# A change to a kernel

A Trainium2 kernel in raw Bass. Each change is traced through the code before it is run; then its result is given, and at the end why.

## The inputs

From the reference program:

~~~python
D_MODEL = 1024
BATCH = 1
SEQ = 2048
DEPTH = 1
CTX_LEN = 256
GRID_W = 64
D_MIX = D_MODEL
HEAD_DIM = 64
D_POOL = D_MIX // 4
D_RWKV = (D_MIX - D_POOL) // 2
D_HGRN = D_MIX - D_POOL - D_RWKV
POOL_WINDOWS = (2, 4, 8, 16)
N_POOL_GROUPS = len(POOL_WINDOWS)
POOL_GROUP = D_POOL // N_POOL_GROUPS
H_RWKV = D_RWKV // HEAD_DIM
H_HGRN = D_HGRN // HEAD_DIM
LORA_W = 64
LORA_A = 64
N_DIR = 2
HGRN_CHUNK = 32
D_RWKV_IN = 3 * D_RWKV + N_DIR * (LORA_W + LORA_A)
D_IN = D_POOL + D_RWKV_IN + 2 * D_HGRN + N_DIR * D_HGRN + D_MIX
ALPHA = float((2 * DEPTH) ** 0.25)
BETA = float((8 * DEPTH) ** -0.25)
LN_EPS = 1e-5
GN_EPS = 64e-5
RMS_EPS = 1e-6
DEPTH_2 = 2
INNER = D_MODEL
A_WIDTH = INNER // 2
B_WIDTH = INNER - A_WIDTH
B_HEADS = B_WIDTH // HEAD_DIM
B_KV_HEADS = B_HEADS // 4
KV_WIDTH = B_KV_HEADS * HEAD_DIM
CONV_WIDTH = 31
Q_BLOCK = 128
ROPE_THETA = 10000.0
C_WIDTH = INNER // 2
C_GROUPS = 4
C_GROUP_DIM = C_WIDTH // C_GROUPS
D_WIDTH = INNER - C_WIDTH
NA_ROWS = 8
def setup_inputs(seed=0):
    out = dict(first_inputs(seed))
    for name, value in second_inputs(seed + 1).items():
        if name != "x":
            out[name + "_2"] = value
    return out
def setup_inputs(seed=0):
    import zlib
    import numpy as np
    out = dict(_drawn_inputs(seed))
    spreads = {}
    factors = {'ctx': 3.826,
     'c_ctx': 3.764,
     'mod_b': 3.835,
     'pool_scale': 4.452,
     'rwkv_w_up': 3.406,
     'rwkv_a0': 8.0,
     'rwkv_gn_g': 7.727,
     'rwkv_gn_b': 8.0,
     'hgrn_norm_g': 7.279,
     'ln_b': 2.872,
     'ctx_2': 4.484,
     'ab_b_ada_2': 8.0,
     'ab_norm_g_2': 8.0,
     'ab_conv_b_2': 8.0,
     'ab_ln_g_2': 8.0,
     'ab_ln_b_2': 8.0,
     'ab_q_norm_g_2': 8.0,
     'ab_k_norm_g_2': 8.0,
     'cd_b_ada_2': 8.0,
     'cd_norm_g_2': 6.981,
     'cd_rpb_2': 8.0}
    for name, (base, spread) in spreads.items():
        noise = np.random.default_rng([zlib.crc32(name.encode()), seed]).standard_normal(out[name].shape)
        drawn = base * np.exp(spread * noise) if base else spread * noise
        out[name] = jnp.asarray(drawn.astype(out[name].dtype))
    for name, factor in factors.items():
        out[name] = (out[name] * factor).astype(out[name].dtype)
    return out
~~~

## The kernel

This version passes the check below. Parts that the changes do not touch are left out, as marked.

~~~python
from contextlib import ExitStack
import numpy as np
import concourse.bass as bass
from concourse import mybir
from concourse.alu_op_type import AluOpType as ALU
F32 = mybir.dt.float32
F32R = mybir.dt.float32r
ACT = mybir.ActivationFunctionType
AX = mybir.AxisListType.X
ds = bass.ds
P = 128
D = 1024
# ... lines 13 to 17 left out
HD = 64
# ... lines 19 to 39 left out
        self.per, self.base, self.n = per, self.done + i * per, 0
# ... lines 41 to 122 left out
    W = 2 * P
# ... lines 124 to 130 left out
    CHUNKS = chunks_lat + [(SEQ, CTX)]
# ... lines 132 to 466 left out
def norm_project(nc, name, x_lat, x_ctx, mod, gain, w, out, groups, ident, eps, later=(), conv=None, rwkv=None):
    NLAT, NCTX = SEQ // P, CTX // P
    TILES = [(x_lat, n, 0, n * P) for n in range(NLAT)] + [(x_ctx, n, 1, SEQ + n * P) for n in range(NCTX)]
    N = len(TILES)
    MC = 384
    PIECES = [(l, c * MC, MC) for l in range(2) for c in range(3 * D // MC)][:12] if later else []
    PIECES += [(2, c, min(MC, 3 * D - c)) for c in range(2 * D, 3 * D, MC)] if later else []
    NX = 3
    HK = KT // 2
    CHUNKS = [(c * NT, NT) for c in range(SEQ // NT)] + [(SEQ, CTX)]
    with ExitStack() as ctx:
# ... lines 478 to 505 left out
        with ExitStack() as ctx1:
# ... lines 507 to 526 left out
            ps = [ctx1.enter_context(nc.psum_tensor(f"{name}n_tr{u}", [P, KT, P], F32)) for u in range(2)]
            if later:
# ... lines 529 to 533 left out
                mp = [ctx1.enter_context(nc.psum_tensor(f"{name}n_mod{u}", [P, NT], F32)) for u in range(2)]
# ... lines 535 to 544 left out
            with nc.Block() as block:
# ... lines 546 to 592 left out
                def _(pe):
                    def piece(q):
# ... lines 595 to 597 left out
                        for x in (2 * q, 2 * q + 1):
# ... lines 599 to 602 left out
                            mm.then_inc(mw_free, 1)
                    def early(j):
# ... lines 605 to 612 left out
                        for k in range(h * KT // SHARES, (h + 1) * KT // SHARES):
                            mm = split_product(nc, e_ps[e][c % 2][:, 0:cnt], [a[:, k, :] for a in w_part[e]],
                                               [a[:, k, t0:t0 + cnt] for a in hT], k == 0, k == KT - 1)
                        if h == SHARES - 1:
                            mm.then_inc(e_full[e], 1)
# ... lines 618 to 637 left out
                def _(act):
# ... lines 639 to 651 left out
                    def load_x(t):
                        src, n, _, _ = TILES[t]
                        act.wait_ge(xn_full, t - NX + 1)
                        act.dma_start(x[t % NX][:], src[n * P:(n + 1) * P, :]).then_inc(x_full[t % NX], 16)
# ... lines 656 to 700 left out
                    if later:
                        early_store((N - LAG - 4) // 4)
                        for c in range((N - LAG - 4 + 3) // 4, PER_TILE):
                            early_out(c)
                            if c == PER_TILE - 1:
                                act.wait_ge(w_full[1], 16)
                                nc.scalar.copy(w_part[0][0][:], w_next).then_inc(w_high, 1)
                            early_store(c)
                        act.wait_ge(e_out[0], 16 * PER_TILE)
                    else:
                        for c in range((N - LAG - 2 + 3) // 4, PER_TILE):
                            early_out(c)
                            if c == PER_TILE - 1:
                                act.wait_ge(w_full[0], 32)
                                nc.scalar.copy(w_part[0][0][:], w_sb[0][:]).then_inc(w_high, 1)
# ... lines 716 to 719 left out
                def _(pool):
# ... lines 721 to 731 left out
                    for t in range(N):
                        to = slice(TILES[t][3], TILES[t][3] + P)
# ... lines 734 to 737 left out
                        split_high(nc.gpsimd, hT[0][:, :, to], hf[t % 2][:]).then_inc(high_ready, 1)
                        pool.wait_ge(high_ready, t + 1)
                        split_low(nc.gpsimd, hT[1][:, :, to], hf[t % 2][:], hT[0][:, :, to]).then_inc(split, 1)
# ... lines 741 to 745 left out
                def _(dve):
# ... lines 747 to 772 left out
                    def biased(q):
                        dve.wait_ge(mw_free, 2 * (q + 1))
                        dve.wait_ge(bias_in[q % 3], (q // 3 + 1) * 16)
                        rows = mo[q % 3][:, 0:PIECES[q][2]]
                        for part in QUARTERS[0:3]:
                            link(nc.vector.tensor_tensor(rows, mp[q % 2][part, 0:PIECES[q][2]], rows, ALU.add))
                        nc.vector.tensor_tensor(rows, mp[q % 2][QUARTERS[3], 0:PIECES[q][2]], rows, ALU.add).then_inc(mo_full, 1)
# ... lines 780 to 786 left out
                    def half(t):
# ... lines 788 to 842 left out
        if conv:
            conv_w, conv_b, conv_out = conv
            K, R, HALF = conv_w.shape[0], conv_w.shape[0] // 2, SEQ // 2
            PARTS = [[(0, HALF, 0, HALF + R, R, 0)], [(HALF, HALF, HALF - R, SEQ, 0, 0), (SEQ, CTX, SEQ, CTX, R, HALF + 2 * R)]]
            SPAN = [HALF, HALF + 2 * R + CTX]
            PADS = [[(0, R)], [(HALF + R, HALF + 3 * R), (HALF + 3 * R + CTX, HALF + 4 * R + CTX)]]
            GROUPS = [(t, half) for t in range(4) for half in range(2)]
# ... lines 850 to 855 left out
            wt, cb = s.sb("wt", [P, 4, K]), s.sb("cb", [P, 4])
# ... lines 857 to 861 left out
        with nc.Block() as block:
            @block.sync
            def _(sp):
                def load_group(i):
                    t, half = GROUPS[i]
# ... lines 867 to 872 left out
                    for _, _, lo, hi, at, base in PARTS[half]:
                        n = hi - lo if base == 0 else hi
                        sp.dma_start(cu[i % 2][:, base + at:base + at + n], out[t * P:(t + 1) * P, lo:lo + n]).then_inc(val_in[i % 2], 16)
                        sp.dma_start(cg[:, base + at:base + at + n], out[(4 + t) * P:(5 + t) * P, lo:lo + n]).then_inc(gate_in, 16)
                def keep_taps(i):
                    t, half = GROUPS[i]
                    sp.wait_ge(tap_done, TAPS[i + 1])
                    for t0, n, _, _, _, base in PARTS[half]:
                        at = base
                        sp.dma_start(conv_out[t * P:(t + 1) * P, t0:t0 + n], cy[i % 2][:, at:at + n]).then_inc(conv_stored[i % 2], 16)
                for n in range(EARLY + 2, M):
# ... lines 884 to 886 left out
                    if conv and n == EARLY + 2:
                        for t in range(4):
                            sp.dma_start(wt[:, t, :], conv_w[:, t * P:(t + 1) * P].rearrange("k p -> p k"), allow_slow_non_contiguous=True).then_inc(taps_in, 16)
# ... lines 890 to 911 left out
            def _(pe):
                for n in range(EARLY, M):
                    pe.wait_ge(w_split, n + 1)
                    for c, (t0, cnt) in chunks(n):
                        if uses(n, c):
                            pe.wait_ge(b_free[c], uses(n, c))
                        for k in range(KT):
                            mm = split_product(nc, ps[c][:, 0:cnt], [a[:, k, :] for a in w_part[n % 2]], [a[:, k, t0:t0 + cnt] for a in hT],
                                               k == 0, k == KT - 1)
                        mm.then_inc(b_full[c], 1)
            def copy_out(eng, copy, n, mine):
                if n >= EARLY + 2:
                    eng.wait_ge(o_out[n % 2], (n - EARLY) // 2 * 16)
                for c, (t0, cnt) in chunks(n):
                    if c in mine:
                        eng.wait_ge(b_full[c], uses(n, c) + 1)
                        copy(o[n % 2][:, t0:t0 + cnt], ps[c][:, 0:cnt]).then_inc(b_free[c], 1)
            @block.vector
            def _(dve):
                def convolve(i):
                    t, half = GROUPS[i]
# ... lines 933 to 948 left out
                    for k in range(K):
                        src, dst = u[:, k:k + SPAN[half]], (cz if k % 2 else y)[:, 0:SPAN[half]]
# ... lines 951 to 955 left out
                        else:
                            dve.wait_ge(tap_done, TAPS[i] + k - 1)
                            x = nc.vector.scalar_tensor_tensor(dst, src, wt[:, t, k:k + 1], dst, ALU.mult, ALU.add)
# ... lines 959 to 963 left out
                    nc.vector.tensor_tensor(y[:, 0:SPAN[half]], y[:, 0:SPAN[half]], cz[:, 0:SPAN[half]], ALU.add).then_inc(tap_done, 1)
# ... lines 965 to 984 left out
            def _(act):
# ... lines 986 to 990 left out
                def cast_weights(n):
# ... lines 992 to 994 left out
                    nc.scalar.copy(w_part[n % 2][0][:], w_sb[n % 2][:]).then_inc(w_high, 1)
# ... lines 996 to 1010 left out
                for n in range(EARLY, 0 if conv else M):
                    copy_out(act, nc.scalar.copy, n, (1, 3))
# ... lines 1013 to 1020 left out
def out_project(nc, name, yT, zT, w, parts, kind, gain, bias):
    a = ALPHA if kind == "ln" else 1.0
    tiles = [(x_in, n, out, token0 + n * P, g) for g, (x_in, _, out, count, token0) in enumerate(parts) for n in range(count)]
    N = len(tiles)
    with ExitStack() as ctx:
# ... lines 1026 to 1050 left out
        rows = [(gate, gate_r[g]) for g, (_, gate, _, _, _) in enumerate(parts)]
        rows += [(gain, gain_r)] * (kind != "plain") + [(bias, bias_r)] * (kind == "ln")
        yv, zv, wv = (v.rearrange("(k p) t -> p k t", p=P) for v in (yT, zT, w))
        eps = 1e-5 if kind == "ln" else 1e-6
        with nc.Block() as block:
            @block.sync
            def _(sp):
                def load_yz(t):
                    cols = slice(tiles[t][3], tiles[t][3] + P)
# ... lines 1060 to 1072 left out
                for row, dst in rows:
# ... lines 1074 to 1083 left out
            def _(act):
# ... lines 1085 to 1088 left out
                for k in range(KT):
                    act.wait_ge(w_full[k], 16)
                    nc.scalar.copy(w_part[0][:, k, :], w_sb[:, k, :]).then_inc(w_high, 1)
# ... lines 1092 to 1105 left out
            def _(pe):
                def products(u, k):
                    for h in range(2):
                        mm = split_product(nc, ps[2 * u + h][:], [a[:, k, :] for a in m_part[u]],
                                           [a[:, k, h * NT:(h + 1) * NT] for a in w_part], k == 0, k == KT - 1)
                    return mm
                for u in range(2):
                    pe.wait_ge(m_split, u + 1)
                    for k in range(KT):
                        if u == 0:
                            pe.wait_ge(w_split, k + 1)
                        mm = products(u, k)
                    mm.then_inc(y_full, 1)
                with pe.Fori(0, N // 2 - 1) as i:
                    for u in range(2):
                        pe.wait_ge(m_split, i * 2 + u + 3)
                        pe.wait_ge(res_ready, i * 2 + u + 1)
                        for k in range(KT):
                            mm = products(u, k)
                        mm.then_inc(y_full, 1)
# ... lines 1126 to 1137 left out
            def _(dve):
# ... lines 1139 to 1144 left out
                def finish(t):
# ... lines 1146 to 1148 left out
                    for h in range(2):
                        c = slice(h * NT, (h + 1) * NT)
# ... lines 1151 to 1185 left out
                dve.wait_ge(rows_in, 16 * len(rows))
# ... lines 1187 to 1191 left out
class Pooling:
    ROWS, W = SEQ // HD, HD
# ... lines 1194 to 1221 left out
    def vector(self, dve):
        link = Chain(dve, self.chain)
        WP = self.W + 2 * POOL_PAD
        inner = slice(POOL_PAD, POOL_PAD + self.W)
        for u in self.u:
            for pad in (slice(0, POOL_PAD), slice(POOL_PAD + self.W, WP)):
                self.nc.vector.memset(u[:, :, pad], 0.0).then_inc(self.zeroed, 1)
        self.nc.vector.memset(self.wd[:], 0.0).then_inc(self.zeroed, 1)
        for t in range(2):
# ... lines 1231 to 1233 left out
            for dst, src, lo, hi, r in ((self.a1, self.u[t], 1, WP, (-1, 0)), (self.a2, self.a1, 2, WP - 1, (-1, 1)),
                                        (self.a4, self.a2, 4, WP - 3, (-2, 2)), (a8, self.a4, 8, WP - 7, (-4, 4)))[0:2 + 2 * t]:
                link(self.nc.vector.tensor_tensor(dst[:, :, lo:hi], src[:, :, lo + r[0]:hi + r[0]], src[:, :, lo + r[1]:hi + r[1]], ALU.add))
            for h, sums in enumerate(((self.a1, self.a2), (self.a4, a8))[t]):
                q = slice(h * HD, (h + 1) * HD)
                link(self.nc.vector.tensor_tensor(self.pooled[t][q], sums[q, :, inner],
                                                  self.cnt[q, t:t + 1, :].broadcast_to([HD, self.ROWS, self.W]), ALU.mult))
# ... lines 1241 to 1270 left out
def rwkv_scan(nc, R, E, masks, levels, eye, ident, YR):
    C = HD
    NG = MT_R
    NU = 2 * NG
    NCX, NLT = CTX // P, SEQ // P
    NS = NCX + NLT
    LV = 6
    NI = NG * (LV - 1)
    X_I, X_AL, X_RH, X_KB, X_V = 0, 1, 2, 3, 5
    K_AL, K_E, K_V, K_M, K_AT, K_S0, K_Z, K_W0 = 0, 1, 3, 5, 9, 10, 11, 12
    K_N = 13
    HEADS = [slice(h * HD, (h + 1) * HD) for h in range(2)]
    CHUNKS = [slice(c * C, (c + 1) * C) for c in range(2)]
    LANES = [(cp, h) for h in range(2) for cp in range(2)]
    FIRST_HALF, SECOND_HALF = 3 * NG, 3 * NG + 1
    FRONTS_AT = 3
    with ExitStack() as ctx:
        s = Scope(nc, ctx, "rsc")
        X = [[s.sb(f"X{b}{u}", [P, 6, P]) for u in range(NU)] for b in range(3)]
        XE = [s.sb(f"XE{b}", [P, 2, P]) for b in range(2)]
        TK = [[s.sb(f"TK{b}{g}", [P, K_N, 2, P]) for g in range(NG)] for b in range(2)]
        W = [[s.sb(f"W{b}{g}", [P, 2, 2, P]) for g in range(NG)] for b in range(2)]
        XA = [s.sb(f"XA{g}", [P, 2, 2, HD]) for g in range(NG)]
        PQ = [s.sb(f"PQ{g}", [P, 2, 2, 2, HD]) for g in range(NG)]
        GY = s.sb("GY", [P, NG, 8, HD])
        Y = [s.sb(f"Y{b}", [P, NG, 4, HD]) for b in range(2)]
        S = [s.sb(f"S{a}", [P, NG, 2, HD]) for a in range(2)]
        mk = s.sb("mk", [P, 2, 6, C])
        lv = s.sb("lv", [P, LV, 2, 2, P])
        ey = s.sb("ey", [P, P])
        idn = s.sb("idn", [P, P])
        e = s.sb("e", [P, NU, 2 * CH])
        inv = [ctx.enter_context(nc.psum_tensor(f"rsc_inv{x}", [P, 2, NT], F32)) for x in range(2)]
        db = ctx.enter_context(nc.psum_tensor("rsc_db", [P, 2, NT], F32))
        gram = ctx.enter_context(nc.psum_tensor("rsc_gram", [P, 2, NT], F32))
        const_in, zeroed = s.sem("const_in"), s.sem("zeroed")
        x_in = [s.sems(f"x_in{b}", NU) for b in range(3)]
        xe_ready, tl_full, tl_done, gram_full, m4_done, start_ready = (
            s.sem(n) for n in ("xe_ready", "tl_full", "tl_done", "gram_full", "m4_done", "start_ready"))
        z_full, z_taken, n_full, n_taken, w_ready = (s.sem(n) for n in ("z_full", "z_taken", "n_full", "n_taken", "w_ready"))
        x12_full, x12_ready, pq_full, pq_ready, gy_full, gy_ready = (
            s.sem(n) for n in ("x12_full", "x12_ready", "pq_full", "pq_ready", "gy_full", "gy_ready"))
        st_full, st_ready, y_full, y_ready, y_out = s.sem("st_full"), s.sem("st_ready"), s.sem("y_full"), s.sem("y_ready"), s.sems("y_out", 2)
        def item(i):
            n, j = divmod(i, NI)
            lev, g = divmod(j, NG)
            return n, lev + 1, g
        def taken(i):
            return i // NI * (NI - NG) + min(i % NI, NI - NG)
        def emitted(n):
            return max(0, n - NCX)
        def front_banks(f):
# ... lines 1323 to 1338 stand in the diff
        with nc.Block() as block:
            @block.sync
            def _(sp):
                def load(n, u):
                    m, d = divmod(u, 2)
                    x, b = X[n % 3][u], n % 3
                    if n < NCX:
# ... lines 1346 to 1357 stand in the diff
                    sp.dma_start(x[:, X_V, :], src[:, 4, :]).then_inc(x_in[b][u], 16)
                for u in range(2):
                    load(0, u)
                for dst, src in ((e, E), (ey, eye), (idn, ident), (mk, masks), (lv, levels)):
                    sp.dma_start(dst[:], src).then_inc(const_in, 16)
                for u in range(2, NU):
                    load(0, u)
                for n in range(1, 3):
                    for u in range(NU):
# ... lines 1367 to 1374 left out
                        sp.wait_ge(y_ready, 2 * emitted(n + 1))
                        for d in range(2):
                            tok = (n - NCX) * P if d == 0 else (NS - 1 - n) * P
                            sp.dma_start(YR[d, :, tok:tok + P].rearrange("(g p) t -> p g t", p=P),
                                         Y[n % 2][:, :, 2 * d:2 * d + 2, :].rearrange("p g c t -> p g (c t)")).then_inc(y_out[n % 2], 16)
                for b in range(2):
                    sp.wait_ge(y_out[b], 32 * len([n for n in range(NCX, NS) if n % 2 == b]))
            @block.gpsimd
            def _(pool):
# ... lines 1384 to 1390 stand in the diff
                    nc.gpsimd.tensor_tensor(x[:, X_I, :].rearrange("p (c t) -> p c t", c=2), ey[:].rearrange("p (c t) -> p c t", c=2),
                                            ends.unsqueeze(2).broadcast_to([P, 2, C]), ALU.mult)
                    nc.gpsimd.tensor_tensor(XE[u % 2][:], x[:, X_KB:X_KB + 2, :], ends.unsqueeze(2).broadcast_to([P, 2, P]), ALU.mult).then_inc(xe_ready, 1)
                def start_of(n, u):
# ... lines 1395 to 1401 stand in the diff
                for n in range(NS):
                    scaled(n, 0)
                    scaled(n, 1)
                    for u in range(NU):
                        start_of(n, u)
                        if u + 2 < NU:
                            scaled(n, u + 2)
            @block.tensor
            def _(pe):
                def mm(out, l, r, start=True, stop=True):
                    return nc.tensor.matmul(out, l, r, start=start, stop=stop)
                def turned(n, u):
                    f = n * NU + u
                    x, to = X[n % 3][u], front_banks(f)
                    pe.wait_ge(xe_ready, f + 1)
                    if f >= NU:
                        pe.wait_ge(m4_done, f)
                    elif f >= 4:
                        pe.wait_ge(m4_done, f - 1)
                    for j, src in enumerate((x[:, X_AL, :], XE[u % 2][:, 0, :], XE[u % 2][:, 1, :], x[:, X_V, :])):
                        t = nc.tensor.transpose(to[:, 0, j * P:(j + 1) * P], src, idn[:])
                    t.then_inc(tl_full, 1)
                def grams(n, u):
                    f = n * NU + u
# ... lines 1426 to 1438 stand in the diff
                    n, lev, g = item(i)
                    tk, wt, d = TK[n % 2][g], W[n % 2][g], inv[i % 2]
                    if lev == 1:
                        pe.wait_ge(start_ready, n * NU + 2 * g + 2)
                        pe.wait_ge(tl_done, n * NU + 2 * g + 2)
                    else:
                        pe.wait_ge(w_ready, i - NG + 1)
                    if i >= 2:
                        if item(i - 2)[1] == LV - 1:
                            pe.wait_ge(w_ready, i - 1)
                        else:
                            pe.wait_ge(n_taken, taken(i - 1))
                    for h in range(2):
# ... lines 1452 to 1463 stand in the diff
                    tk, wt, d = TK[n % 2][g], W[n % 2][g], inv[i % 2]
                    pe.wait_ge(z_taken, i + 1)
                    for h in range(2):
# ... lines 1467 to 1473 stand in the diff
                    pe.wait_ge(w_ready, n * NI + NI - NG + g + 1)
                    if g:
                        pe.wait_ge(gy_ready, n * NG + g)
                    elif n:
                        pe.wait_ge(st_ready, 2 * n)
                        if emitted(n):
                            pe.wait_ge(y_ready, 2 * emitted(n))
# ... lines 1481 to 1488 stand in the diff
                    pe.wait_ge(x12_ready, n * NG + g + 1)
                    for u in range(2):
                        for cp, h in LANES:
                            z = other(CHUNKS[cp])
                            last = mm(db[HEADS[h], cp, u * P:(u + 1) * P], XA[g][z, u, h, :], pair(tk, z, h, u, K_E + cp, K_M + 1 + 2 * cp))
                    last.then_inc(pq_full, 1)
                def gains(n, g):
                    tk = TK[n % 2][g]
                    pe.wait_ge(pq_ready, n * NG + g + 1)
                    for u in range(2):
                        for cp, h in LANES:
                            mm(db[HEADS[h], cp, u * P:u * P + HD], tk[:, K_E + cp, u, HEADS[h]], tk[:, K_V + cp, u, HEADS[h]])
                        for cp, h in LANES:
                            last = mm(db[HEADS[h], cp, u * P + HD:(u + 1) * P], tk[:, K_V + cp, u, HEADS[h]], tk[:, K_M + 1 + 2 * cp, u, HEADS[h]])
                    last.then_inc(gy_full, 1)
                def state(n, x):
# ... lines 1505 to 1510 left out
                    for g in range(NG):
                        for u in range(2):
                            cp = x if u == 0 else 1 - x
                            for q in HEADS:
                                at = g * P + u * HD
                                last = mm(db[q, 0, at:at + HD], PQ[g][q, u, cp, 0, :], S[x][q, g, u, :])
                    last.then_inc(st_full, 1)
# ... lines 1518 to 1521 left out
                    for g in range(NG):
                        for u in range(2):
                            cp = x if u == 0 else 1 - x
                            for q in HEADS:
                                at = g * P + u * HD
                                last = mm(db[q, 1, at:at + HD], S[x][q, g, u, :], PQ[g][q, u, cp, 1, :])
                    last.then_inc(y_full, 1)
# ... lines 1529 to 1550 left out
                            (turned, grams)[part](n + 1, u)
            @block.scalar
            def _(act):
                def turned(n, u):
                    f = n * NU + u
                    act.wait_ge(tl_full, f + 1)
                    tk, to = TK[n % 2][u // 2], front_banks(f)[:, 0, :].rearrange("p (a t) -> p a t", a=4)
                    nc.scalar.copy(tk[:, K_AL:K_V + 1, u % 2, :], to)
                    nc.scalar.copy(tk[CHUNKS[1], K_V + 1, u % 2, :], to[CHUNKS[1], 3, :]).then_inc(tl_done, 1)
                def asked(i):
# ... lines 1561 to 1568 stand in the diff
                    nc.scalar.mul(XA[g][:], made[:, :, :, 0, :], -1.0)
                    for cp, t in enumerate(CHUNKS):
                        z = other(t)
                        last = nc.scalar.mul(TK[n % 2][g][z, K_V + cp, :, :].rearrange("p u (h k) -> p u h k", h=2), made[z, :, :, 1, :], -1.0)
                    last.then_inc(x12_ready, 1)
                def gains(n, g):
                    act.wait_ge(gy_full, n * NG + g + 1)
                    nc.scalar.copy(GY[:, g, :, :].rearrange("p (c x) k -> p c (x k)", c=2), db[:, :, 0:2 * P]).then_inc(gy_ready, 1)
                act.wait_ge(const_in, 16 * 5)
                for u in range(NU):
# ... lines 1579 to 1588 left out
            def _(dve):
                def grams(n, u):
                    f = n * NU + u
                    dve.wait_ge(gram_full, f + 1)
                    dst = TK[n % 2][u // 2][:, K_M:K_M + 6, u % 2, :].rearrange("p a (h t) -> p h a t", h=2)
                    src = front_banks(f)[:, :, 0:6 * C].rearrange("p h (a t) -> p h a t", a=6)
                    nc.vector.tensor_tensor(dst, src, mk[:, u % 2, :, :].unsqueeze(1).broadcast_to([P, 2, 6, C]), ALU.mult).then_inc(m4_done, 1)
                def grown(i):
                    n, lev, g = item(i)
# ... lines 1598 to 1613 stand in the diff
                        src = db[:, :, u * P:(u + 1) * P].rearrange("p c (a t) -> p c a t", a=2)
                        plus = X[n % 3][2 * g + u][:, X_I:X_RH + 1:X_RH - X_I, :].rearrange("p a (c t) -> p c a t", c=2)
                        last = nc.vector.tensor_tensor(PQ[g][:, u, :, :, :], src, plus, ALU.add)
                    last.then_inc(pq_ready, 1)
                def state(n, x):
                    dve.wait_ge(st_full, 2 * n + x + 1)
                    dve.wait_ge(gy_ready, n * NG + NG)
                    sums, ys = (db[:, b, 0:NG * P].rearrange("p (g u k) -> p g u k", g=NG, u=2) for b in range(2))
                    gs = GY[:, :, 0::6, :] if x == 0 else GY[:, :, 4:1:-2, :]
# ... lines 1623 to 1628 left out
                    to = Y[n % 2][:, :, 0::3, :] if x == 0 else Y[n % 2][:, :, 1:3, :]
                    gy = GY[:, :, 1::6, :] if x == 0 else GY[:, :, 5:2:-2, :]
                    nc.vector.tensor_tensor(to, ys, gy, ALU.add).then_inc(y_ready, 1)
# ... lines 1632 to 1645 left out
def hgrn(nc, PT, q0, i0, z0, masks, ident, head_ones, YH):
    LV = 6
# ... lines 1648 to 1653 left out
    NU = NP * CH
    ORDER = ((0, 1), (1, 0))
    LEAD, NK = 3, 5
    PAIRS = LV // 2
    MC = 2 * PAIRS * HD
    REGIONS = (slice(0, HALF), slice(HALF, SEQ), slice(SEQ, T))
    BLOCKS = [T >> (j + 1) for j in range(LV - 1)]
    STARTS = [sum(BLOCKS[:j]) for j in range(LV)]
    with ExitStack() as ctx:
# ... lines 1663 to 1668 left out
        LVL = [s.sb(f"lv{u}", [P, LV, HALF]) for u in range(2)]
        mk, idn = s.sb("mk", [P, 2, MC]), s.sb("idn", [P, P])
        ones = s.sb("ones", [P, P])
        KI = [s.sb(f"KI{u}", [P, 3, P]) for u in range(NK)]
        PR = [s.sb(f"P{u}", [P, 2, MC]) for u in range(2)]
        S = [s.sb(f"S{u}", [P, HD]) for u in range(6)]
        Y = [s.sb(f"Y{u}", [P, HALF]) for u in range(2)]
        sc = [ctx.enter_context(nc.psum_tensor(f"hg_sc{u}", [P, 2, NT], F32)) for u in range(2)]
        yb = ctx.enter_context(nc.psum_tensor("hg_yb", [P, 2, NT], F32))
        tb = [ctx.enter_context(nc.psum_tensor(f"hg_tb{u}", [P, NT], F32)) for u in range(2)]
# ... lines 1679 to 1690 left out
        def region(d, w):
            return REGIONS[w] if w == 2 else slice(runs(d)[w], runs(d)[w] + HALF)
# ... lines 1693 to 1696 left out
        def factors(p, j, r):
# ... lines 1698 to 1700 left out
            return late.broadcast_to([P, n, 2 ** j]), early.broadcast_to([P, n, 2 ** j])
# ... lines 1702 to 1708 left out
        def side(a, j):
            x = (a + j) % 2
            return slice(x * HD, (x + 1) * HD)
        def spot(a, j):
            x = a * PAIRS + j // 2
            return slice(x * HD, (x + 1) * HD)
        with nc.Block() as block:
# ... lines 1716 to 1747 left out
            def _(act):
# ... lines 1749 to 1763 left out
                def level(p, w, j):
# ... lines 1765 to 1775 left out
                    nc.scalar.copy(early, keys).then_inc(k_level[w], 1)
                    act.wait_ge(q_step[w], (LV + 1) * p + j + 1)
                    nc.scalar.copy(late, asks).then_inc(q_level[w], 1)
                def turned(g):
# ... lines 1780 to 1783 left out
                    nc.scalar.copy(KI[g % NK][:].rearrange("p a t -> p (a t)"), tb[g % 2][:, 0:3 * P]).then_inc(t_evac, 1)
                def keep(g):
# ... lines 1786 to 1791 left out
                    nc.scalar.copy(Y[w][:, t:t + P].rearrange("p (a t) -> p a t", a=2), yb[:, :, 0:HD]).then_inc(y_kept, 1)
# ... lines 1793 to 1819 left out
            def _(dve):
# ... lines 1821 to 1859 left out
                def state(g, i):
                    p, n, m, d, c = unit(g)
                    at = 2 * c + ORDER[d][i]
                    dve.wait_ge(sc_prod, g + 1)
                    kv = sc[g % 2][:, ORDER[d][i], MC:MC + HD]
                    new = S[(2 * g + i + 1) % 6]
                    if n == 0 and i == 0:
                        dve.wait_ge(block_step, LV * (p + 1))
                        x = nc.vector.tensor_copy(new[:], kv)
                    else:
                        dve.wait_ge(states, 2 * g + i)
                        x = nc.vector.scalar_tensor_tensor(new[:], S[(2 * g + i) % 6][:], ec[p % 2][:, at:at + 1], kv, ALU.mult, ALU.add)
                    x.then_inc(states, 1)
                def mask(g):
# ... lines 1874 to 1876 left out
                    pattern = mk[:, d:d + 1, :].broadcast_to([P, 2, MC])
# ... lines 1878 to 1886 left out
                def asks_times_keys(p, i):
                    m = PHASES[p][0]
                    t = slice(i * NT, (i + 1) * NT)
# ... lines 1890 to 1895 left out
                def times_v(p, i):
                    m = PHASES[p][0]
                    t = slice(i * NT, (i + 1) * NT)
# ... lines 1899 to 1953 left out
            def _(pe):
                def turn(g):
# ... lines 1956 to 1963 left out
                    for a in range(2):
                        chunk, ra = slice(c * P + a * HD, c * P + (a + 1) * HD), slice(a * HD, (a + 1) * HD)
                        nc.tensor.matmul(tb[g % 2][ra, 0:P], ke[p % 2][:, chunk], idn[:], start=True, stop=True)
                    for a in range(2):
                        chunk = slice(c * P + a * HD, c * P + (a + 1) * HD)
                        for x in range(2):
                            last = nc.tensor.matmul(tb[g % 2][x * HD:(x + 1) * HD, (1 + a) * P:(2 + a) * P], v[m % 2][:, chunk], idn[:], start=True, stop=True)
                    last.then_inc(t_prod, 1)
                def front(g):
# ... lines 1973 to 1977 left out
                    for a in range(2):
                        for h in range(2):
                            ra, rh = slice(a * HD, (a + 1) * HD), slice(h * HD, (h + 1) * HD)
                            last = nc.tensor.matmul(sc[g % 2][rh, a, MC:MC + HD], KI[g % NK][ra, 0, rh], KI[g % NK][ra, 1 + a, rh], start=True, stop=True)
                    if c < NLT:
# ... lines 1983 to 1986 left out
                        for j in range(LV):
                            for h in range(2):
                                for a in range(2):
# ... lines 1990 to 1992 left out
                                    last = nc.tensor.matmul(sc[g % 2][side(a, j), h, spot(a, j)], LVL[w][rh, j, tl], LVL[w][rh, j, tl], start=True, stop=True)
                    last.then_inc(sc_prod, 1)
# ... lines 1995 to 2010 left out
                def back(g):
                    p, n, m, d, c = unit(g)
                    pe.wait_ge(pr_ready, latents(g + 1))
                    for i in range(PAIRS):
                        for a in range(2):
                            for h in range(2):
                                rh = slice(h * HD, (h + 1) * HD)
                                last = nc.tensor.matmul(yb[rh, a, 0:HD], KI[g % NK][:, 1 + a, rh], PR[g % 2][:, h, spot(a, 2 * i)],
                                                        start=False, stop=(i + 1 == PAIRS))
                    last.then_inc(y_prod, 1)
                def same(p, i):
# ... lines 2022 to 2028 left out
                    for h in range(2):
                        rh = slice(h * HD, (h + 1) * HD)
                        last = nc.tensor.matmul(yb[rh, i % 2, :], ones[:, rh], k[p % 2][:, i * NT:(i + 1) * NT], start=True, stop=True)
                    last.then_inc(same_prod, 1)
# ... lines 2033 to 2048 left out
def head_norm(nc, name, items, mean_ones, gather, spread, rope=None, before=None, later=None):
    with ExitStack() as ctx:
        s = Scope(nc, ctx, name)
        WMAX = max(it["w"] for it in items)
        NI, SLOTS, W, NG = len(items), 3, SEQ // 8, 8
# ... lines 2054 to 2066 left out
        inv = [s.sb(f"inv{u}", [P, W]) for u in range(2)]
# ... lines 2068 to 2070 left out
        bank = [banks[0:4], banks[4:8]]
        first = before[0](nc, ctx, *before[1], banks[4:8])
        MC = 384
        PIECES = [c * MC for c in range(4, 3 * D // MC)] if later else []
# ... lines 2075 to 2083 left out
        sums, means, centered, squared, gathered, root, inverse = (
            s.sem(n) for n in ("sums", "means", "centered", "squared", "gathered", "root", "inverse"))
# ... lines 2086 to 2093 left out
        with nc.Block() as block:
            @block.sync
            def _(sp):
# ... lines 2097 to 2105 left out
                for dst, src in ((mo, mean_ones), (ga, gather), (sp_, spread)):
                    sp.dma_start(dst[:], src).then_inc(const_in, 16)
# ... lines 2108 to 2115 left out
                if rope:
                    for dst, src in ((cs[:, 0, :], rope[0]), (cs[:, 1, :], rope[1]), (sw[:], rope[2])):
                        sp.dma_start(dst, src).then_inc(const_in, 16)
# ... lines 2119 to 2147 left out
            def _(dve):
# ... lines 2149 to 2159 left out
                def invert(n):
                    dve.wait_ge(root, n + 1)
                    nc.vector.reciprocal(inv[n % 2][:], inv[n % 2][:]).then_inc(inverse, 1)
# ... lines 2163 to 2212 left out
            def _(pe):
# ... lines 2214 to 2251 left out
                for n in range(NI + 1):
# ... lines 2253 to 2261 left out
                    if 0 <= q < len(PIECES):
                        pe.wait_ge(act_ready, 1)
                        pe.wait_ge(mw_full[q], 32)
                        for k in range(KT):
                            mm = nc.tensor.matmul(mp[q][QUARTERS[k % 4], 0:MC], cond_act[:, k, :], mw[q][:, k, :], start=(k < 4), stop=(k >= KT - 4))
                        mm.then_inc(mod_sum, 1)
            @block.scalar
            def _(act):
# ... lines 2270 to 2274 left out
                for n, it in enumerate(items):
# ... lines 2276 to 2286 left out
                    nc.scalar.activation(inv[n % 2][:], bank[n % 2][0][:, 0:W], ACT.Sqrt, bias=ep[:, n:n + 1]).then_inc(root, 1)
class Conformer:
    CHUNKS = [(c * NT, NT) for c in range(4)] + [(SEQ, CTX)]
# ... lines 2290 to 2294 left out
        self.rows = yT[0:self.NTL * P, :].rearrange("(t p) n -> p t n", p=P)
        self.y = [s.sb(f"y{c}", [P, self.NTL, NT]) for c in range(len(self.CHUNKS))]
        self.sq = [s.sb(f"sq{u}", [P, self.NTL, NT]) for u in range(2)]
        self.inv = [s.sb(f"inv{u}", [P, NT]) for u in range(2)]
# ... lines 2299 to 2303 left out
    def loads(self, sp):
        sp.dma_start(self.mo[:], self.mean_ones).then_inc(self.mean_in, 16)
        for c, (t0, n) in enumerate(self.CHUNKS):
            sp.dma_start(self.y[c][:, :, 0:n], self.rows[:, :, t0:t0 + n]).then_inc(self.y_in[c], 16)
# ... lines 2308 to 2421 left out
def attention(nc, QK, VT, ident, tops, yT, row0):
    NK = T // P
    SC = HD ** -0.5
    BLOCKS = [(kv, pair, c * NT, NT, range(NK)) for kv in range(2) for pair in range(2) for c in range(SEQ // NT)]
# ... lines 2426 to 2429 left out
    TILES = [sum(len(x[4]) for x in BLOCKS[:b]) for b in range(NB + 1)]
# ... lines 2431 to 2441 left out
    NBUF = 5
    HIGH, LOW = (slice(0, HD), slice(HD, P)), (slice(HD, P), slice(0, HD))
# ... lines 2444 to 2462 left out
        idn, one = s.sb("idn", [P, P]), s.sb("one", [P, HD])
# ... lines 2464 to 3335 left out
    lv = np.zeros((P, 2, 7, P), f)
# ... lines 3337 to 3348 left out
        first, last = -small[:, 0].T, -small[:, 0]
# ... lines 3350 to 3355 left out
    inv = f(10000.0) ** (-np.arange(16, dtype=f) / f(16))
# ... lines 3357 to 3397 left out
~~~

## The check

Each version is built for the chip and then run in the instruction-level simulator with its race detector on. The run must end, and the outputs must be finite and agree with the reference within bounds. A version can fail by a data race, a semaphore race, a deadlock, NaN or inf, wrong values, a read of memory that it has not written, or a refusal by the build. The simulator fills memory that was never written with NaN and refuses most reads of bytes that still belong to an earlier tile. The race detector takes semaphore waits and drains, with what follows from them, as order. Queue order serves between TensorE's matmuls and transposes, except in the row-tile case below; on another engine it does not order a compute instruction's write after an earlier compute instruction's read, whatever the distance. It also counts as data races, when nothing orders them, two engines on one PSUM bank and 32-partition quadrant, reads included; two matmuls from different row tiles of one tiling mode into one bank and quadrant; and two Pool instructions in which different Q7 cores both read or both write the same 16 partitions, the cores being counted from each operand's start partition. A wait on an engine's compute instruction covers its earlier compute instructions. Most reads of SBUF or PSUM bytes last written under another tensor's name are refused, padding included.

## Change 1, to the kernel above

~~~diff
--- before.py
+++ after.py
@@ -1323,16 +1323,14 @@
             return (inv[0], inv[1], db, gram, db, gram)[f] if f < NU else gram
         def other(t):
             return slice(C, P) if t.start == 0 else slice(0, C)
-        def rows_of(u, t):
-            return other(t) if u == 0 else t
-        def pair(tk, rows, h, u, a, b, v=0):
+        def rows_of(t):
+            return other(t)
+        def pair(tk, rows, h, u, a, b):
             both = tk[rows, :, :, :].rearrange("p a u (h t) -> p (a u h) t", h=2)
-            x, y = 4 * a + 2 * u + h, 4 * b + 2 * (1 - u if v else u) + h
+            x, y = 4 * a + 2 * u + h, 4 * b + 2 * u + h
             return both[:, x:y + 1:y - x, :]
-        def alpha_rho(x, h, u, cp):
+        def alpha_rho(x, h, cp):
             flat = x[HEADS[h], :, :].rearrange("p a t -> p (a t)")
-            if u % 2:
-                return x[HEADS[h], X_AL:X_RH + 1, CHUNKS[cp]]
             if cp == 0:
                 return flat[:, X_AL * P + C:X_AL * P + 3 * C].rearrange("p (a t) -> p a t", a=2)
             return flat[:, X_AL * P:X_AL * P + 6 * C].rearrange("p (a t) -> p a t", a=2)[:, :, 0:C]
@@ -1346,12 +1344,9 @@
                         src = R[NS - 1 - n if d else NLT + n, m, d]
                     else:
                         src = R[NLT - 1 - (n - NCX) if d else n - NCX, m, d]
-                    if d:
-                        sp.dma_start(x[:, X_AL:X_RH + 1, :], src[:, 0:2, :]).then_inc(x_in[b][u], 16)
-                    else:
-                        sp.dma_start(x[:, X_RH, :], src[:, 1, :]).then_inc(x_in[b][u], 16)
-                        for t in CHUNKS:
-                            sp.dma_start(x[:, X_AL, other(t)], src[:, 0, t]).then_inc(x_in[b][u], 16)
+                    sp.dma_start(x[:, X_RH, :], src[:, 1, :]).then_inc(x_in[b][u], 16)
+                    for t in CHUNKS:
+                        sp.dma_start(x[:, X_AL, other(t)], src[:, 0, t]).then_inc(x_in[b][u], 16)
                     keys = x[:, X_KB:X_KB + 2, :].rearrange("p a (c t) -> p (a c) t", c=2)
                     sp.dma_start(keys[:, 1:3, :], src[:, 2, :].rearrange("p (c t) -> p c t", c=2)).then_inc(x_in[b][u], 16)
                     sp.dma_start(keys[:, 0:4:3, :], src[:, 3, :].rearrange("p (c t) -> p c t", c=2)).then_inc(x_in[b][u], 16)
@@ -1384,7 +1379,7 @@
                 def scaled(n, u):
                     f = n * NU + u
                     x = X[n % 3][u]
-                    pool.wait_ge(x_in[n % 3][u], (n // 3 + 1) * (96 if u % 2 == 0 else 64))
+                    pool.wait_ge(x_in[n % 3][u], (n // 3 + 1) * 96)
                     if f >= 2:
                         pool.wait_ge(tl_full, f - 1)
                     ends = e[:, u, 2 * n:2 * n + 2]
@@ -1395,7 +1390,7 @@
                     g, d = u // 2, u % 2
                     pool.wait_ge(m4_done, n * NU + u + 1)
                     tk = TK[n % 2][g]
-                    nc.gpsimd.tensor_tensor(W[n % 2][g][:, d, :, :], tk[:, K_S0:K_AT - 1:-1, d, :], ey[:].unsqueeze(1).broadcast_to([P, 2, P]),
+                    nc.gpsimd.tensor_tensor(W[n % 2][g][:, :, d, :], tk[:, K_S0:K_AT - 1:-1, d, :], ey[:].unsqueeze(1).broadcast_to([P, 2, P]),
                                             ALU.add).then_inc(start_ready, 1)
                 nc.gpsimd.memset(S[0][:], 0.0).then_inc(zeroed, 1)
                 pool.wait_ge(const_in, 16 * 5)
@@ -1426,13 +1421,14 @@
                     x, to = X[n % 3][u], front_banks(f)
                     pe.wait_ge(tl_done, f + 1)
                     for cp in range(2):
-                        for h in range(2):
-                            mm(to[:, h, cp * P:(cp + 1) * P], x[HEADS[h], X_KB + cp, :], alpha_rho(x, h, u, cp))
+                        for half in CHUNKS:
+                            for h in range(2):
+                                mm(to[half, h, cp * P:(cp + 1) * P], x[HEADS[h], X_KB + cp, half], alpha_rho(x, h, cp))
                     for cp, h in LANES:
                         be = slice(C, P) if cp == 0 else slice(0, C)
-                        mm(to[other(CHUNKS[cp]), h, 4 * C:5 * C], x[HEADS[h], X_AL, rows_of(u % 2, CHUNKS[cp])], x[HEADS[h], X_KB + cp, be])
+                        mm(to[other(CHUNKS[cp]), h, 4 * C:5 * C], x[HEADS[h], X_AL, rows_of(CHUNKS[cp])], x[HEADS[h], X_KB + cp, be])
                     for cp, h in LANES:
-                        be, al = slice(C, P) if cp == 0 else slice(0, C), rows_of(u % 2, CHUNKS[cp])
+                        be, al = slice(C, P) if cp == 0 else slice(0, C), rows_of(CHUNKS[cp])
                         last = mm(to[al, h, 5 * C:6 * C], x[HEADS[h], X_KB + cp, be], x[HEADS[h], X_AL, al])
                     last.then_inc(gram_full, 1)
                 def asked(i):
@@ -1452,12 +1448,12 @@
                         for u in range(2):
                             for cp, t in enumerate(CHUNKS):
                                 z = other(t)
-                                last = mm(d[rows_of(u, t), u, HEADS[h]], tk[z, K_M + 2 * cp, u, HEADS[h]], wt[z, u, 1, HEADS[h]])
+                                last = mm(d[rows_of(t), 0, u * P + h * HD:u * P + (h + 1) * HD], tk[z, K_M + 2 * cp, u, HEADS[h]], wt[z, 1, u, HEADS[h]])
                     if lev == 1:
                         for h in range(2):
                             for u in range(2):
                                 for cp, t in enumerate(CHUNKS):
-                                    last = mm(d[rows_of(u, t), 1 - u, P + h * HD:P + (h + 1) * HD], tk[t, K_M + 2 * cp, u, HEADS[h]], tk[t, K_V + cp, u, HEADS[h]])
+                                    last = mm(d[rows_of(t), 1, u * P + h * HD:u * P + (h + 1) * HD], tk[t, K_M + 2 * cp, u, HEADS[h]], tk[t, K_V + cp, u, HEADS[h]])
                     last.then_inc(z_full, 1)
                 def grown(i):
                     n, lev, g = item(i)
@@ -1467,7 +1463,7 @@
                         for u in range(2):
                             for z in CHUNKS:
                                 at = u * P + h * HD
-                                last = mm(d[z, 0, at:at + HD], tk[z, K_Z, u, HEADS[h]], wt[z, u, 0, HEADS[h]])
+                                last = mm(d[z, 0, at:at + HD], tk[z, K_Z, u, HEADS[h]], wt[z, 0, u, HEADS[h]])
                     last.then_inc(n_full, 1)
                 def solved(n, g):
                     tk, wt = TK[n % 2][g], W[n % 2][g]
@@ -1481,8 +1477,8 @@
                     for h in range(2):
                         for u in range(2):
                             for t in CHUNKS:
-                                z = rows_of(u, t)
-                                last = mm(db[other(t), u, h * P:(h + 1) * P], wt[z, u, 0, HEADS[h]], pair(tk, z, h, u, K_AL, K_W0, 1))
+                                z = rows_of(t)
+                                last = mm(db[other(t), u, h * P:(h + 1) * P], wt[z, 0, u, HEADS[h]], pair(tk, z, h, u, K_AL, K_W0))
                     last.then_inc(x12_full, 1)
                 def moves(n, g):
                     tk = TK[n % 2][g]
@@ -1561,8 +1557,8 @@
                     n, lev, g = item(i)
                     act.wait_ge(z_full, i + 1)
                     k = 2 if lev == 1 else 1
-                    nc.scalar.copy(TK[n % 2][g][:, K_Z:K_Z + k, :, :].rearrange("p a u t -> p u a t"),
-                                   inv[i % 2][:, :, 0:k * P].rearrange("p u (a t) -> p u a t", a=k)).then_inc(z_taken, 1)
+                    nc.scalar.copy(TK[n % 2][g][:, K_Z:K_Z + k, :, :].rearrange("p a u t -> p a (u t)"),
+                                   inv[i % 2][:, 0:k, 0:2 * P]).then_inc(z_taken, 1)
                 def solved(n, g):
                     act.wait_ge(x12_full, n * NG + g + 1)
                     made = db[:, :, 0:2 * P].rearrange("p u (h a k) -> p u h a k", h=2, a=2)
@@ -1598,16 +1594,13 @@
                     dve.wait_ge(n_full, i + 1)
                     wt = W[n % 2][g]
                     new = inv[i % 2][:, 0, 0:2 * P].rearrange("p (u t) -> p u t", u=2)
-                    made = nc.vector.copy_predicated(wt[:, :, 0, :], lv[:, lev, :, 0, :].bitcast(mybir.dt.uint32), new)
+                    made = nc.vector.copy_predicated(wt[:, 0, :, :], lv[:, lev, :, 0, :].bitcast(mybir.dt.uint32), new)
                     if lev == LV - 1:
                         made.then_inc(w_ready, 1)
                         return
                     made.then_inc(n_taken, 1)
                     dve.wait_ge(n_taken, taken(i + 1))
-                    nc.vector.transpose(wt[:, 0, 1, :], wt[:, 0, 0, :])
-                    for t in CHUNKS:
-                        last = nc.vector.transpose(wt[other(t), 1, 1, :], wt[t, 1, 0, :])
-                    last.then_inc(w_ready, 1)
+                    nc.vector.transpose(wt[:, 1, :, :].rearrange("p u t -> p (u t)"), wt[:, 0, :, :].rearrange("p u t -> p (u t)")).then_inc(w_ready, 1)
                 def moves(n, g):
                     dve.wait_ge(pq_full, n * NG + g + 1)
                     for u in range(2):
~~~

### Trace

1. The diff, hunk by hunk.
 - Helpers: `rows_of` always gives `other(t)`, `pair` loses `v`, `alpha_rho` loses `u`.
 - Load: direction 1 now stores `X_AL` with its halves swapped; six DMAs instead of four on `x_in[b][u]`.
 - `scaled`: the wait is 96 per round for all u.
 - `start_of`: W is indexed `[:, :, d, :]`, so its axes become (v, u) instead of (u, v).
 - PE `grams`: the first product is split into two 64-row outputs; `rows_of` has one argument.
 - PE `asked`: all Z blocks go to bank 0 of `inv[i % 2]`, all level-1 W0 blocks to bank 1.
 - PE `grown` and `solved`: new W indices, `pair` without the crossing.
 - ACT `asked`: the copy maps bank to slot.
 - DVE `grown`: the predicated copy uses `wt[:, 0]`; one [128, 256] transpose replaces three.

2. Semaphore count. For d = 1 the DMAs are RH, two AL, two `keys`, one V: 6 × 16 = 96. At n = 0 the wait is 96, at n = 3 it is 192, at n = 17 (slot 2, round 6) 576. The old 64 was 4 × 16. Equal, and each wait is the full sum of its round. Could a later round fill a count early? The reload gate is in lines left out, but direction 0 already ran 96 through the same `load` and nothing direction-specific appears in the printed part. Every column of X_AL is written: t = 0:64 lands in 64:128, and t = 64:128 in 0:64.

3. `alpha_rho` on swapped data. With X_AL = 1, P = 128, C = 64, cp = 0 takes flat 192:320: AL's second half (alpha chunk 0), then RH's first half (rho chunk 0). cp = 1 takes 128:512 as two rows of 192, first 64 of each: 128:192 is AL's first half (alpha chunk 1), 320:384 is RH's second half (rho chunk 1). The order [alpha, rho] equals the old direction-1 slice, so mask slots 0..3 keep their meaning. The tile has 768 columns, so 512 is inside.

4. The split product in `grams`. `to[half, h, cp*128:(cp+1)*128]` has 64 partitions × 128 columns; lhsT is [64, 64], rhs [64, 2, 64]. The halves of lhsT columns are the halves of output rows, so the result is the old one. Do two row tiles meet in one bank and quadrant? Row tile is `HEADS[h]` and the bank is h, for these and the slot 4 and 5 products. Never. Each has start=True and nothing accumulates later, so the cleared bits of the bank do no harm, by the Trainium skill's PSUM page: bits are cleared, not data.

5. Slots 4 and 5. For cp = 0, `be` is 64:128 (src 2, chunk 0), and alpha chunk 0 is in columns 64:128 = `other`. Slot 4 has output rows 64:128, as before. Slot 5 for direction 1 moves from rows 0:64 to 64:128. cp = 1 fills 0:64. Both halves of all six slots are written before `gram_full`, so the DVE multiply reads no unwritten word. Would the mask differ by half? Slot 5 at each half holds a product within one chunk, so a mask for chunk-local order is the same for both halves; the host lines building `masks` and `levels` are left out. No printed line gives a chunk-dependent mask, and the same level tensor and `ey` must serve both chunks.

6. `start_of`. `K_S0:K_AT - 1:-1` is 10:8:-1, slots 10 and 9, shape [P, 2, P]. The output `W[:, :, d, :]` is [P, 2, P]; v = 0 gets slot 10, v = 1 slot 9. Both now have chunk t at `other(t)`. d = 0 and d = 1 together fill W before `start_ready` reaches n*NU + 2g + 2, which `asked` waits for. All operands are SBUF and start at partition 0, so each Q7 core keeps its own partitions.

7. `asked`, Z part. cp = 0: z = 64:128; lhsT `tk[z, K_M]` has beta chunk 0 on rows, rhs `wt[z, 1, u]` chunk 0 on rows, output rows 64:128, bank 0, columns u*128 + h*64. cp = 1 goes 0:64 to 0:64. Column starts are 0, 64, 128, 192, each once per half. Is there a clash between row tiles in bank 0 now that both directions share it? Row tile z writes only quadrants of z, so no quadrant sees two row tiles. With the old crossed direction 1 it would have; the layout change removes that.

8. `asked`, level 1. lhsT and rhs are on rows t, outputs on `other(t)`, bank 1. Every bank-1 product crosses, every bank-0 product is straight, so again one row tile per quadrant. `tk[t, K_M + 2 * cp]` at t holds src 3 × alpha for that chunk (keys column blocks 0 and 3), and V is unswapped at t. W0 for chunk t lands at `other(t)`.

9. ACT copy. At level 1 k = 2: destination [P, 2, 256] (slots 11 and 12, `(u t)` contiguous), source `inv[:, 0:2, 0:256]`. Bank 0 becomes K_Z, bank 1 K_W0, u order kept. At levels 2 to 5 k = 1 reads only bank 0, the only bank written then. Shapes agree. Writer and reader stay on `z_full` and `z_taken`.

10. `grown` on PE. `tk[z, K_Z, u]` and `wt[z, 0, u]` both carry the chunk at z; output `d[z, 0, at]`. It overwrites Z after `z_taken >= i + 1`, so ACT has read it. For reuse at i + 2, `n_taken` or `w_ready` covers DVE's read of bank 0; bank 1 at a next level-1 item was read by ACT before `grown`, whose `n_full` precedes the DVE step waited for. No bank conflict follows from moving Z.

11. DVE `grown`. `wt[:, 0, :, :]`, `lv[:, lev, :, 0, :]` and `new` are each [P, 2, P]. Then the transpose has [128, 256] in and out. The Trainium skill's VectorE page says this transpose works by independent 32×32 blocks. Is that sufficient for 64-wide W? Transposes happen after levels 1 to 4 only; blocks then span at most 2^5 = 32, and level 5 returns first. The same limit held for the old [128, 128] and [64, 128] calls, whose second shape also shows a non-square operand. 256 columns are 8 whole blocks, so each 32-column block, u included, maps to its own place. No partition shift is wanted now, as v = 0 and v = 1 share rows.

12. Ordering of that transpose. It reads `wt[:, 0]` after `n_taken >= taken(i + 1)`, incremented by the predicated copy. For i = 0 this is 1. It overwrites v = 1, last read by PE `asked(i)`, which precedes `z_full`, `z_taken`, `n_full`. `w_ready` is still one per item: the single transpose, or the copy at level 5. The removed block carried no wait of its own.

13. `solved`. z = `other(t)`: `wt[z, 0, u]` and K_AL at z (transpose of swapped AL gives alpha chunk t at z) and K_W0 at z agree. `pair` indices: x = 2u + h, y = 48 + 2u + h, at most 51 of 52 rows, stop 52. Output `db[z, u, ...]` comes from row tile z only. The result rows equal the old ones, `other(t)`, so ACT's `XA` and K_V copies and `moves` are undisturbed. `moves` calls `pair` without `v`, so its signature fits. `X_I` and `X_RH`, added in DVE `moves`, were never swapped.

14. Weighing. The data path of direction 1 is moved consistently at load, grams, start, asked, grown and solved. The riskiest access is Z of both directions in one bank, closed by the output row `rows_of(t)` being equal to z in `d[rows_of(t), 0, ...]`. What remains is the unseen host mask and the builder's view of a 256-column transpose. The forecast is a pass.

Verdict before the run: it passes the check (chance of passing: 88 in 100).

### Result

The version passed the check. It also gave the right result on a Trainium2 chip.

## Why change 1 passed

A near version failed with a data race:

~~~text
PsumBankConflict: PSUM bank conflict (core 0): PE WRITE(rsc_inv0) and the earlier PE WRITE(rsc_inv0) both use PSUM bank 1, partitions 64-95, and nothing orders them: the earlier instruction is PE instruction #4230 and engine PE is only synchronized with PE instructions through #4191. PSUM collision: two Tensor Engine matmuls from different row tiles (stationary operands at SBUF partitions 64 and 0, tiling mode 64x64) write the same PSUM bank quadrant (partitions 64-127 and 64-127) without ordering. The PE array runs different row tiles of one tiling mode concurrently; on trn2 this is NRT error 1004 (PSUM_COLLISION) at 4 or more fp32 columns per matmul and silently wrong sums at 1-2 columns.
[cut]
~~~

From that version to this one (the hunks that bear on the fault; 2 others are left out):

~~~diff
--- before.py
+++ after.py
@@ -1449,10 +1449,10 @@
                             for cp, t in enumerate(CHUNKS):
                                 z = other(t)
-                                last = mm(d[rows_of(t), u, HEADS[h]], tk[z, K_M + 2 * cp, u, HEADS[h]], wt[z, 1, u, HEADS[h]])
+                                last = mm(d[rows_of(t), 0, u * P + h * HD:u * P + (h + 1) * HD], tk[z, K_M + 2 * cp, u, HEADS[h]], wt[z, 1, u, HEADS[h]])
                     if lev == 1:
                         for h in range(2):
                             for u in range(2):
                                 for cp, t in enumerate(CHUNKS):
-                                    last = mm(d[rows_of(t), 1 - u, P + h * HD:P + (h + 1) * HD], tk[t, K_M + 2 * cp, u, HEADS[h]], tk[t, K_V + cp, u, HEADS[h]])
+                                    last = mm(d[rows_of(t), 1, u * P + h * HD:u * P + (h + 1) * HD], tk[t, K_M + 2 * cp, u, HEADS[h]], tk[t, K_V + cp, u, HEADS[h]])
                     last.then_inc(z_full, 1)
                 def grown(i):
@@ -1558,6 +1558,6 @@
                     act.wait_ge(z_full, i + 1)
                     k = 2 if lev == 1 else 1
-                    nc.scalar.copy(TK[n % 2][g][:, K_Z:K_Z + k, :, :].rearrange("p a u t -> p u a t"),
-                                   inv[i % 2][:, :, 0:k * P].rearrange("p u (a t) -> p u a t", a=k)).then_inc(z_taken, 1)
+                    nc.scalar.copy(TK[n % 2][g][:, K_Z:K_Z + k, :, :].rearrange("p a u t -> p a (u t)"),
+                                   inv[i % 2][:, 0:k, 0:2 * P]).then_inc(z_taken, 1)
                 def solved(n, g):
                     act.wait_ge(x12_full, n * NG + g + 1)
~~~

The easiest break is in `asked`, where Z blocks and level-1 W0 blocks meet in one `inv` tensor. With direction 1's alpha swapped, `rows_of(t)` is `other(t)` for both directions. Every Z product reads stationary rows z and writes rows z. Every W0 product reads rows t and writes `other(t)`.

The near version still chose the bank by direction: Z went to `d[rows_of(t), u, ...]`, W0 to `1 - u`. The second bank then held straight Z of u = 1 and crossed W0 of u = 0. On rows 64:128 those come from row tiles 64 and 0, as the message says for `rsc_inv0`; this pair is likely, since the message names no lines. The first bank pairs Z of u = 0 with W0 of u = 1 in the same way.

The passing version puts all Z in bank index 0 and all W0 in bank index 1, so each quadrant of a bank sees one row tile. The ACT copy follows with `inv[i % 2][:, 0:k, 0:2 * P]`. In the kernel before the change, direction 1 had Z crossed and W0 straight, which made the `u` and `1 - u` banks uniform.

The deciding rule, from the message and the Trainium skill's PSUM page, is that different row tiles of one tiling mode may not write one bank and quadrant unordered.

The trace in hindsight. The forecast was right. Steps 7 and 8 decided it: Z stays on its own rows in bank index 0, W0 crosses in bank index 1, and step 7 tested the row-tile clash directly. Recounted and holding: 6 × 16 = 96 and 576 at n = 17, flat columns 192:320 and 128:512, slots 10 and 9, 52 rows in `pair`, and spans of 32 after level 4. Step 2 rested on an unseen reload gate, step 5 on the unseen `masks` and `levels`, and step 14 on the builder's view of a 256-column transpose. The pass in the simulator and the right result on the chip settle these for this kernel's inputs.

To carry over. When a layout change turns a crossed 64-row matmul into a straight one, list for each PSUM bank and quadrant the stationary start partition of every product written without a wait between, and regroup the banks so that only one row tile remains in each.
